# Two transformer layers with attention, pooling, gated feed-forward and RMS norms

A Trainium2 kernel in raw Bass, and a series of changes to it. Each change is traced through the code, then its result is given.

The kernel records the instructions of the PE, DVE, ACT, Pool and SP queues in Python lists, and `finish` emits each list on its engine. Every signalled instruction returns a token, a semaphore with a count, and later instructions wait on the tokens passed to them; `Slots` hands out PSUM banks and SBUF buffers in turn, together with the tokens of their last users. `attend` is a software pipeline over units: at step n it issues the scores of unit n, then the fill functions, the transposes of unit n - 3, the exponential, and the value products of earlier units. In the first layer 32 `kind_a` units are followed by 32 `kind_b` units, and the `PTB` buffers of the second kind lie over the `PTA` buffers of the first. `zeros` clears the blocks that masked units never write, behind the tokens that `now()` collects from the compute queues.

## The inputs

The reference program's inputs, by name, type and shape:

~~~text
x: float32 [1, 512, 1024]
norm_mix_pre: float32 [1, 1024]
w_in: float32 [1, 1024, 1536]
q_norm_a: float32 [1, 64]
k_norm_a: float32 [1, 64]
sink_b: float32 [1, 8]
group_norm_a: float32 [1, 512]
group_norm_b: float32 [1, 512]
w_out: float32 [1, 1024, 1024]
norm_mix_post: float32 [1, 1024]
norm_ffn_pre: float32 [1, 1024]
w_gate: float32 [1, 1024, 2816]
w_up: float32 [1, 1024, 2816]
w_down: float32 [1, 2816, 1024]
norm_ffn_post: float32 [1, 1024]
norm1_g_2: float32 [1, 1024]
w_in_2: float32 [1, 1024, 2056]
b_forget_2: float32 [1, 8]
w_pool_2: float32 [1, 4, 128, 128]
pool_scale_2: float32 [1, 512]
w_out_2: float32 [1, 1024, 1024]
norm2_g_2: float32 [1, 1024]
w_gate_2: float32 [1, 1024, 2816]
w_up_2: float32 [1, 1024, 2816]
w_down_2: float32 [1, 2816, 1024]
final_g_2: float32 [1024]
~~~

## The kernel

This version passes the check below. Parts that the changes do not touch are left out, as marked.

~~~python
import concourse.bass as bass
from concourse import mybir
from contextlib import ExitStack
F32 = mybir.dt.float32
F32R = mybir.dt.float32r
ALU = mybir.AluOpType
ACT = mybir.ActivationFunctionType
AX = mybir.AxisListType
D, S, NT, KD = 1024, 512, 4, 8
HD = 64
FC = 22
EPS = 1e-6
NEG = -1e30
SBUF0 = 16512
O_XN, O_GR, O_ID, O_IDR, O_SM = 0, 16384, 24576, 25088, 25600
O_RAW, RAW_N, RAW_B = 27648, 3, 4160
O_SPL, SPL_N, SPL_B = O_RAW + RAW_N * RAW_B, 4, 8320
O_H = O_SPL + SPL_N * SPL_B
O_Z = O_H + 32768
Z_B = 212832 - O_Z
C_GMIX, C_GN, C_PS, C_SINK, C_BF, C_SEL, C_M, C_QG, C_KG, C_N = 0, 8, 16, 20, 28, 36, 44, 52, 116, 184
class Sem:
    def __init__(self, name, handle):
        self.name, self.handle, self.n = name, handle, 0
class Queue:
    def __init__(self):
        self.items, self.seen, self.sem = [], {}, None
    def wait(self, *after):
        for t in after:
            if t is None:
                continue
            if isinstance(t, list):
                self.wait(*t)
                continue
            sem, n = t
            if self.seen.get(sem.name, 0) < n:
                self.seen[sem.name] = n
                self.items.append((None, sem.handle, n))
    def __call__(self, fn, *after):
        self.wait(*after)
        self.sem.n += 1
        self.items.append((fn, self.sem.handle, 1))
        return (self.sem, self.sem.n)
    def quiet(self, fn, *after):
        self.wait(*after)
        self.items.append((fn, None, 0))
    def dma(self, out, in_, sem, *after):
        self.wait(*after)
        sem.n += 16
        self.items.append((lambda e: e.dma_start(out, in_), sem.handle, 16))
        return (sem, sem.n)
    def last(self):
        return (self.sem, self.sem.n) if self.sem.n else None
    def run(self, eng):
        for fn, sem, n in self.items:
            if fn is None:
                eng.wait_ge(sem, n)
            elif sem is None:
                fn(eng)
            else:
                fn(eng).then_inc(sem, n)
class Slots:
    def __init__(self, slots):
        self.free = [(s, []) for s in slots]
    def take(self):
        return self.free.pop(0)
    def give(self, slot, *tokens):
        self.free.append((slot, list(tokens)))
def build_kernel(nc, a, out):
    ctx = ExitStack()
    def at(name, shape, dtype, off):
        return nc.alloc_sbuf_tensor_at(name, shape, dtype, offset=SBUF0 + off)
    def sem(name):
        return Sem(name, ctx.enter_context(nc.semaphore(name)))
    with ctx:
        sp, pe, dve, act, pool = Queue(), Queue(), Queue(), Queue(), Queue()
        queues = dict(pe=pe, dve=dve, act=act, pool=pool)
        def phase(name):
            for k, q in queues.items():
                q.sem = sem(f"{k}_{name}")
        marks = {}
        def now():
            return [q.last() for q in queues.values()]
        XN = at("XN", [128, NT, D], F32, O_XN)
        GR = at("GR", [128, 2, D], F32, O_GR)
        IDF = at("IDF", [128, 128], F32, O_ID)
        IDR = at("IDR", [128, 128], F32R, O_IDR)
        SMC = at("SMC", [128, C_N], F32, O_SM)
        WRK = at("WRK", [128, 512 - C_N], F32, O_SM + 4 * C_N)
        RAW = at("RAW", [128, RAW_N, RAW_B // 4], F32, O_RAW)
        SPL = at("SPL", [128, SPL_N, 2, SPL_B // 8], F32R, O_SPL)
        HT = at("HT", [128, KD, 2, S], F32R, O_H)
        def z(name, shape, dtype, off):
            n = 4
            for s in shape[1:]:
                n *= s
            assert off % 32 == 0 and off + n <= Z_B, (name, off, n, Z_B)
            return at(name, shape, dtype, O_Z + off)
        PS = ctx.enter_context(nc.psum_tensor("PS", [128, 8 * 512], F32))
        def bank(b, n=512, o=0):
            return PS[:, b * 512 + o:b * 512 + o + n]
        banks = Slots(range(8))
        wcol = [0]
        def work(n):
            c = wcol[0]
            wcol[0] += n
            assert wcol[0] <= 512 - C_N, wcol
            return WRK[:, c:c + n]
        def f(x):
            return x.bitcast(F32)
# ... lines 111 to 118 left out
        def a_copy(o, i, *after, scale=None):
            if scale is None:
                return act(lambda e: e.activation(o, i, ACT.Copy), *after)
            return act(lambda e: e.activation(o, i, ACT.Copy, scale=scale), *after)
# ... lines 123 to 126 left out
        def ts(q, o, x, s1, s2, op0, op1, *after):
            if s2 is None:
                return q(lambda e: e.tensor_scalar(o, x, s1, None, op0), *after)
            return q(lambda e: e.tensor_scalar(o, x, s1, s2, op0, op1), *after)
        def stt(o, x, s, y, op0, op1, *after):
            return dve(lambda e: e.scalar_tensor_tensor(o, x, s, y, op0, op1), *after)
        def copy(q, o, i, *after):
            return q(lambda e: e.tensor_copy(o, i), *after)
        def zero(q, o, *after):
            return q(lambda e: e.memset(o.bitcast(F32), 0.0), *after)
        o_sem = [sem(f"out{i}") for i in range(2 * NT)]
        def finish():
            for s in o_sem:
                sp.wait((s, s.n))
            with nc.Block() as block:
                block.sync(sp.run)
                block.tensor(pe.run)
                block.vector(dve.run)
                block.scalar(act.run)
                block.gpsimd(pool.run)
        class Slot:
# ... lines 148 to 151 left out
        def plan(src, n, slots=None):
            first = len(units)
            for i in range(src.shape[0]):
                if slots is None:
                    slot = ring[turn_of[0] % SPL_N]
                    turn_of[0] += 1
                else:
                    slot = slots[i]
                units.append((src[i], n, slot))
            return first
        raw_sem = [sem(f"raw{i}") for i in range(RAW_N)]
        raw_free = [None] * RAW_N
        loaded, ready, wstate = {}, {}, dict(load=0, split=0)
        def w_load():
            i = wstate["load"]
# ... lines 167 to 170 left out
            r = i % RAW_N
            loaded[i] = sp.dma(RAW[:, r, 0:n], src, raw_sem[r], raw_free[r])
        def w_split():
            i = wstate["split"]
            if i >= len(units) or units[i][2].busy:
                return False
            assert not wstate.get("open")
            wstate["split"] += 1
            _, n, slot = units[i]
# ... lines 180 to 208 left out
        def w_get(i):
            while wstate["split"] <= i:
                assert w_split(), (i, wstate)
            return (units[i][2].hi, units[i][2].lo), ready[i]
# ... lines 213 to 216 left out
        Z_QB, Z_KA, Z_KB, Z_VA, Z_VB, Z_QA = 0, 16384, 24576, 32768, 43008, 53248
        Z_PT, Z_P, Z_MSK, Z_SQ = 69632, 94208, 102400, 103936
        Z_XD, Z_ED = 8192, 40960
        XO = [z(f"XO{n}", [128, 2, 1024], F32R, o) for n, o in enumerate((Z_QA, Z_QA + 8192, Z_KA, Z_VA))]
        XD = [z(f"XD{n}", [128, 2, 1024], F32R, Z_XD + 8192 * n) for n in range(4)]
# ... lines 222 to 224 left out
        U_IN = plan(a["w1a"], 512)
        plan(a["w1"], 1024)
        U_OUT = plan(a["wo1"][0:4], 1024)
        plan(a["wo1"][4:8], 1024, xo)
        U_GU = plan(a["wgu1"], 1024)
# ... lines 230 to 234 left out
        U_DN = plan_down(a["wd1"])
        U_FU = plan(a["wfu"], 1040)
        U_V = plan(a["wv"], 1024)
        U_QK = plan(a["wqk"], 1024)
        U_BAND = plan(a["band"], 1024)
        U_WP = plan(a["wpool"], 512)
# ... lines 241 to 248 left out
        XT = z("XT", [128, KD, S], F32, Z_PT)
# ... lines 250 to 266 left out
        QA = z("QA", [128, 8, S], F32R, Z_QA)
        QB = z("QB", [128, 8, S], F32R, Z_QB)
        QBf = z("QBf", [128, 8, S], F32, Z_QB)
        KA = z("KA", [128, 2, 2, S], F32R, Z_KA)
        KB = z("KB", [128, 2, 2, S], F32R, Z_KB)
        VA = z("VA", [128, NT, 2, 320], F32R, Z_VA)
        VB = z("VB", [128, NT, 2, 320], F32R, Z_VB)
        MSK = z("MSK", [128, 384], F32, Z_MSK)
        SQ = z("SQ", [128, S], F32, Z_SQ)
        TABA = z("TABA", [128, 2, NT, HD], F32, 86016)
        TG = z("TG", [128, 4, NT, HD], F32, 88064)
        TMP = [z("TMP0", [128, 3, S], F32, 92160), z("TMP1", [128, 3, S], F32, Z_PT),
               z("TMP2", [128, 3, S], F32, Z_PT + 6144)]
        ST = [z("ST0", [128, 8, 128], F32R, 98304), z("ST1", [128, 8, 128], F32R, Z_PT + 12288)]
        STB = at("STB", [128, 8, 128], F32R, O_H + 6 * 4096)
        TABB = at("TABB", [128, 2, NT, HD], F32, O_GR + 4096)
        TB2 = at("TB2", [128, S], F32, O_GR + 6144)
        JUNK = GR[:, 0, :]
        MH = work(8)
        ONE = work(2)
# ... lines 287 to 395 left out
        def kv_norm():
# ... lines 397 to 399 left out
            T, KR = TMP[s], TMP[s2][:, 0:2, :].rearrange("p a (i n) -> p (a i) n", n=256)
# ... lines 401 to 545 left out
        LAG = 3
        def zero_blocks(places, keys, *after):
            out_ = []
            for h in (0, 1):
                ks = [set(keys(2 * h)), set(keys(2 * h + 1))]
                js = sorted(ks[0] | ks[1])
                for q in (0, 1):
                    for j in js:
                        if j not in ks[q]:
                            out_ += [zero(pool, x[:, :, j - js[0], q * 128:(q + 1) * 128], *after) for x in places[h]]
            return out_
        def attend(unit, P, fill):
# ... lines 558 to 563 left out
            def step_scores(u):
                kind, p, h, e, i = unit[u]
                mask, sink = kind.get("mask"), kind.get("sink")
                d = st[u]
                n = 128 * len(kind["keys"](i))
                b, free = banks.take()
                t_s = kind["scores"](p, e, i, bank(b, n), free)
                (cols, cfree), (ps, pfree) = ring5.take(), p_slots.take()
                nm, den, rd = (cols[:, c:c + 1] for c in range(3))
                pt = P[:, ps, 0:n]
                if sink is not None:
                    t_sk = copy(pool, P[:, ps, n:n + 1], sink(2 * p + e), pfree, t_nsink)
                if mask is None:
                    t_m = dve(lambda e_: e_.tensor_reduce(nm, bank(b, n), AX.X, ALU.max, negate=True), t_s, cfree)
                    src = bank(b, n)
                else:
                    m, t_mask = mask(i)
                    init = 3e38 if sink is None else nsink[:, 2 * p + e:2 * p + e + 1]
                    t_m = dve(lambda e_: e_.tensor_tensor_reduce(pt, bank(b, n), m, -1.0, init, ALU.add, ALU.min, nm),
                              t_s, cfree, pfree, t_mask, t_nsink)
                    banks.give(b, t_m)
                    src = pt
                if sink is not None:
                    src, t_m = P[:, ps, 0:n + 1], [t_m, t_sk]
                d.update(cols=cols, ps=ps, pt=pt, n=n, src=src, t_m=t_m, nm=nm, den=den, rd=rd, pfree=pfree, b=b)
            def step_exp(u):
                kind, p, h, e, i = unit[u]
                d = st[u]
                nm, den, src = d["nm"], d["den"], d["src"]
                if kind.get("mask") is None:
                    d["e"] = a_fn(d["pt"], src, ACT.Exp, d["t_m"], d["pfree"], bias=nm, accum_out=den)
                    banks.give(d["b"], d["e"])
                else:
                    d["e"] = a_fn(src, src, ACT.Exp, d["t_m"], bias=nm, scale=-1.0, accum_out=den)
# ... lines 598 to 603 left out
            def step_turn(u):
                kind, p, h, e, i = unit[u]
                d = st[u]
                ks = kind["keys"](i)
                j0, j1 = span(kind, h)
                if i % 2 == 0:
                    d["pt_slot"] = kind["pt"][h].take()
                else:
                    d["pt_slot"] = st[u - 1]["pt_slot"]
                PT, free = d["pt_slot"]
                b, bfree = banks.take()
                for c in range(len(ks)):
                    fn = (lambda c: lambda e_: e_.transpose(bank(b, 128, c * 128), d["pt"][:, c * 128:(c + 1) * 128],
                                                            IDF[:, :]))(c)
                    if c == len(ks) - 1:
                        t = pe(fn, d["p"], bfree, t_idf)
                    else:
                        pe.quiet(fn, d["p"], bfree, t_idf)
                p_slots.give(d["ps"], t)
                q = (i % 2) * 128
                dst = lambda hl: PT[:, hl, ks[0] - j0:ks[-1] + 1 - j0, q:q + 128]
                blocks = bank(b, d["n"]).rearrange("p (c d) -> p c d", d=128)
                th = a_copy(dst(0), blocks, t, free)
                tl = tt(dve, dst(1), blocks, f(dst(0)), ALU.subtract, th, free)
                banks.give(b, tl)
                d["t"] = [th, tl]
            def step_pv(u, part):
                kind, p, h, e, i = unit[u]
                j0, j1 = span(kind, h)
                PT = st[u]["pt_slot"][0]
                js = list(range(j0, j1))
                cut_ = (len(js) + 1) // 2
                mine = js[:cut_] if part == 0 else js[cut_:]
                if h == 0 and e == 0 and part == 0:
                    ot[0] = banks.take()
                ob, free = ot[0]
                for j in mine:
                    first = h == 0 and e == 0 and j == j0
                    last = j == j1 - 1
                    t = mm3(bank(ob, 256, h * 256), kind["values"](p, e, j),
                            (PT[:, 0, j - j0, :], PT[:, 1, j - j0, :]), first, last and h == 1 and e == 1,
                            after=[free, st[u]["t"], st[u - 1]["t"], kind["t_v"]], signal=last)
                if part == 1:
                    kind["pt"][h].give(PT, t, st[u]["pt_slot"][1])
                    if h == 1 and e == 1:
                        banks.give(ob, *kind["done"](p, bank(ob), t))
            for n in range(n_units + LAG + 3):
                if n < n_units:
                    step_scores(n)
                if 0 <= n - 1 < n_units:
                    step_norm(n - 1)
                for fn in fill.get(n, ()):
                    fn()
                if 0 <= n - LAG < n_units:
                    step_turn(n - LAG)
                if n < n_units:
                    step_exp(n)
                for lag, part in ((LAG + 1, 0), (LAG + 2, 1)):
                    u = n - lag
                    if 0 <= u < n_units and unit[u][4] % 2 == 1:
                        step_pv(u, part)
        def pairs(kind):
            return [(kind, p, h, e, i) for p in range(4) for h in (0, 1) for e in (0, 1) for i in (2 * h, 2 * h + 1)]
        def mt(k):
            return HT[:, k, 0, :], HT[:, k, 1, :]
        t_mt = [None] * 8
        SQSA = at("SQSA", [128, S], F32, O_GR)
        SQSB = z("SQSB", [128, S], F32, Z_VA + 8192)
        def group_norm_chunk(k0, sqs, sq_state, t_free):
            def done(p, ob, t):
                k = k0 + p
                g = SMC[:, C_GN + k:C_GN + k + 1]
                hi, lo = mt(k)
                th = a_copy(hi, ob, t, t_free, scale=g)
                t_sq = a_fn(sqs if p == 0 else SQ[:, :], ob, ACT.Square, t, sq_state["free"], sq_state.get("sq"))
                tl = stt(lo, ob, g, f(hi), ALU.mult, ALU.subtract, th, t_sq, t_free)
                if p == 0:
                    sq_state["t"] = t_sq
                else:
                    sq_state["t"] = sq_state["sq"] = tt(pool, sqs, sqs, SQ[:, :], ALU.add, t_sq, sq_state["t"])
                t_mt[k] = [th, tl]
                return t_sq, tl
            return done
        def group_rstd(r, sqs, sq_state):
# ... lines 688 to 692 left out
            return rsqrt(r, r, 4, t)
        def qk_scores(Q, K, keys, t_q, t_k):
            def scores(p, e, i, o, free):
                ks = keys(i)
                kk = slice(ks[0] * 128, ks[-1] * 128 + 128)
                q = Q[:, 2 * p + e, tile(i)]
                pe.quiet(mm(o, q, K[:, p // 2, 0, kk], True, False), free, t_q[i], [t_k[j] for j in ks])
                return pe(mm(o, q, K[:, p // 2, 1, kk], False, True))
            return scores
        t_tb2, rope_t = [None], {}
        def rope_piece(i, n):
# ... lines 704 to 708 left out
            if n < 2:
                co = TABB[:, 0, i, :].unsqueeze(1).unsqueeze(1).to_broadcast([128, 2, 2, HD])
                rope_t[i, n] = tt(pool, v(dst), v(src), co, ALU.mult, t_qb[i], t_tabb)
            elif n < 4:
                c2 = slice(0, 4)
                x, y = ((0, 32), (32, 0))[n - 2]
                si = TABB[:, 1, i, x:x + 32].unsqueeze(1).unsqueeze(1).to_broadcast([128, 4, 2, 32])
                rope_t[i, n] = tt(pool, v(tb)[:, :, :, x:x + 32], v(QBf[:, c2, tile(i)])[:, :, :, y:y + 32], si,
                                  ALU.mult, t_qb[i], t_tb2[0], t_tabb)
            else:
                c = slice(2 * (n - 4), 2 * (n - 4) + 2)
# ... lines 720 to 724 left out
        def q_b_round(i):
            R = QBf[:, 4:8, tile(i)].rearrange("p c (h d) -> p c h d", d=HD)
            dst = lambda o: STB[:, :, o:o + HD].rearrange("p (c h) d -> p c h d", h=2)
            th = a_copy(dst(0), R, t_tb2[0], stb[0], t_ht_free)
            stb[0] = [th, tt(dve, dst(HD), R, f(dst(0)), ALU.subtract, th)]
        def q_b_turn(i):
            t, t_qb[i] = turn_halves(STB, stb[0], [QB[:, 0:4, tile(i)], QB[:, 4:8, tile(i)]], (act, act))
            stb[0] = [stb[0], t]
        PTA = [z(f"PTA{n}", [128, 2, NT, 256], F32R, Z_PT + 8192 * n) for n in range(3)]
        PTB = [z(f"PTB{n}", [128, 2, 3, 256], F32R, Z_PT + 6144 * n) for n in range(4)]
        P = z("P", [128, 4, S], F32, Z_P)
        q_a_turn(3)
        pt_a = Slots(PTA)
        for sl in pt_a.free + p_slots.free:
            sl[1].append(now())
        t_msk = sp.dma(MSK[:, :], a["mask"][:, 0:384], c_sem[4])
        t_ht_free = []
        sqa, sqb = dict(free=[]), dict(free=[])
        def start_b():
            parts3[7]()
            w_split()
            q_b_raw()
            t_ht_free.append(pe.last())
            sqa["free"].append(now())
        va = lambda V: (lambda p, e, j: tuple(V[:, j, hl, 64 + 128 * (p // 2) - 64 * e:192 + 128 * (p // 2) - 64 * e]
                                              for hl in (0, 1)))
        keys_a = lambda i: range(NT)
        keys_b = lambda i: range(max(0, i - 1), min(NT - 1, i + 1) + 1)
        pt_b = [Slots(PTB[2:4]), Slots(PTB[0:2])]
        def zeros(kind_pt, keys, h):
            places = [[], []]
            places[h] = [x for x, _ in kind_pt[h].free]
            t = [now(), zero_blocks(places, keys, now())]
            for _, after in kind_pt[h].free:
                after.append(t)
        kind_a = dict(pt=[pt_a, pt_a], keys=keys_a, scores=qk_scores(QA, KA, keys_a, t_qa, t_ka), values=va(VA), t_v=t_va,
                      done=group_norm_chunk(0, SQSA[:, :], sqa, t_ht_free))
        kind_b = dict(pt=pt_b, keys=keys_b, scores=qk_scores(QB, KB, keys_b, t_qb, t_kb), values=va(VB), t_v=t_vb,
                      mask=lambda i: (MSK[:, 128:384] if i == 0 else MSK[:, 0:256] if i == 3 else MSK[:, 0:384], t_msk),
                      sink=lambda h: nsink[:, h:h + 1],
                      done=group_norm_chunk(4, SQSB[:, :], sqb, t_ht_free))
        ra, rb = work(4), work(4)
        t_r = {}
        def stats_a():
            t_r["a"] = group_rstd(ra, SQSA[:, :], sqa)
            for n in range(2):
                t_gr[n] = sp.dma(GR[:, n, :], a["gain"][n].to_broadcast([128, D]), g_sem[n], now())
            sqb["free"].append(pe.last())
            sqb["sq"] = sqa["sq"]
            for slot in xo:
                slot.busy, slot.free = False, pe.last()
        bo = [[None, None] for _ in range(NT)]
        t_o = {}
        def out_part(i, part, ks):
            bo[i][part] = [banks.take() for _ in range(2)]
            for c in range(2):
                for n, (u, k) in enumerate(ks):
                    t_o[i, part, c] = out_unit(i, part, c, u, k, n == 0, n == len(ks) - 1, n == len(ks) - 1)
        def out_unit(i, part, c, u, k, first, last, signal):
            pair, t_w = w_get(u)
            m = mt(k)
            b, free = bo[i][part][c]
            return mm3(bank(b), (m[0][:, tile(i)], m[1][:, tile(i)]), cut(pair, c * 512, 512), first, last,
                       after=[free if first else None, t_w, t_mt[k]], signal=signal)
        def out_3(part, ks):
            i = NT - 1
            if bo[i][part] is None:
                bo[i][part] = [banks.take() for _ in range(2)]
            for u, k in ks:
                for c in range(2):
                    t = t_o[i, part, c] = out_unit(i, part, c, u, k, k % 4 == 0, k % 4 == 3, True)
                w_done(u, t, pump=False)
        half_a = [(U_OUT + k, k) for k in range(4)]
        half_b = [(U_OUT + k, k) for k in range(4, 8)]
        t_gr = [None, None]
        fill = {}
        def put(n, fn):
            fill.setdefault(n, []).append(fn)
        put(0, parts3[6])
        put(1, start_b)
        for i in range(NT):
            for n in range(6):
                put(2 + 7 * i + n, lambda i=i, n=n: rope_piece(i, n))
            put(9 + 7 * i, lambda i=i: q_b_round(i))
            put(11 + 7 * i, lambda i=i: q_b_turn(i))
        put(32 + LAG + 3, stats_a)
        at_step = 34 + LAG + 3
        for n in range(4):
            for fn in w_pieces():
                put(at_step, fn)
                at_step += 1
        put(64 + LAG + 1, lambda: out_part(0, 0, half_a))
        put(32 + LAG, lambda: zeros(pt_b, keys_b, 0))
        put(32 + LAG + 2, lambda: zeros(pt_b, keys_b, 1))
        attend(pairs(kind_a) + pairs(kind_b), P, fill)
        t_attn = now()
        HALF = (slice(0, 512), slice(512, 1024))
        ecols = Slots([work(3) for _ in range(6)])
        def row_rstd(srcs, junk, *after):
            cols, cf = ecols.take()
            sq = [a_fn(junk[:, HALF[c]], src, ACT.Square, t, cf, *after, scale=1.0 / 32, accum_out=cols[:, c:c + 1])
                  for c, (src, t) in enumerate(srcs)]
            t = ts(dve, cols[:, 0:1], cols[:, 0:1], cols[:, 1:2], EPS, ALU.add, ALU.add, *sq)
            return cols, sq, rsqrt(cols[:, 2:3], cols[:, 0:1], 1, t)
        def add_normed(i, srcs, gain, t_gain, E, gap, *after):
            cols, sq, t_r_ = row_rstd(srcs, E[:, 1, :], *after)
            gap()
            read, t_xi = [], []
            for c, (src, t) in enumerate(srcs):
                read.append(stt(E[:, 0, HALF[c]], src, cols[:, 2:3], gain[:, HALF[c]], ALU.mult, ALU.mult,
                                t_r_, sq, t, t_gain, *after))
                t_xi.append(tt(pool if c and i < NT - 1 else dve, XN[:, i, HALF[c]], XN[:, i, HALF[c]], E[:, 0, HALF[c]], ALU.add,
                               read[-1]))
            ecols.give(cols, read)
            return read, t_xi
        def normed(i, t_xi, gain, t_gain, E, gap, *after):
            cols, sq, t_r_ = row_rstd([(XN[:, i, HALF[c]], t_xi[c]) for c in range(2)], E[:, 1, :], *after)
            gap()
            t = [stt(E[:, 1, h], XN[:, i, h], cols[:, 2:3], gain[:, h], ALU.mult, ALU.mult, t_r_, sq, t_gain, *after)
                 for h in HALF]
            ecols.give(cols, t)
            return t
        t_h = [None] * NT
        hbuf = {}
        def turn_h(E, slots):
            def turn_(i):
                s, t_n = hbuf.pop(i)
                toks = []
                for half in range(2):
                    t, t2 = turn(lambda c, half=half: E[:, s, 1, half * 512 + c * 128:half * 512 + (c + 1) * 128],
                                 t_n[half], 4, lambda hl: HT[:, 4 * half:4 * half + 4, hl, tile(i)])
                    toks.append(t2)
                slots.give(s, t)
                t_h[i] = toks
            return turn_
        def no_gap():
            pass
        def both(gaps):
            def run():
                gaps[0]()
                gaps[1]()
            return run
        def tail(m, m3, chain, turn_):
            m(0)
            chain(0, [no_gap, no_gap])
            m(1)
            chain(1, [no_gap, no_gap])
            m(2)
            turn_(0)
            m3[0]()
            def gap():
                turn_(1)
                w_split()
            chain(2, [gap, w_split])
            m3[1]()
            w_split()
            w_split()
            m3[2]()
            m3[3]()
            chain(3, [lambda: turn_(2), no_gap])
        def ffn(u0, G, SG, GP, t_low, t_high, turn_):
            sg, gp = Slots([0, 1]), Slots([0, 1])
            t_g = []
            def products(u, b, free, c0, n, first, last, done, mid=None):
                pair, t_w = w_get(u)
                for k in range(KD):
                    if k == 5 and mid:
                        mid()
                    t = mm3(bank(b, n, c0), cut(pair, k * 128, 128), ht(k, c0, n), first and k == 0, last and k == 7,
                            after=[free, t_w, t_h[c0 // 128:(c0 + n) // 128]], signal=k == 7)
                if done:
                    w_done(u, t)
                return t
            def post(fc, bg, bu, tg, tu):
                t_z = t_low if fc < 11 else t_high
                s, sf = sg.take()
                q, qf = gp.take()
                t = a_fn(SG[:, s, :], bank(bg), ACT.Silu, tg, sf, t_z)
                banks.give(bg, t)
                t2 = tt(dve, GP[:, q, :], SG[:, s, :], bank(bu), ALU.mult, t, tu, qf, t_z)
                sg.give(s, t2)
                banks.give(bu, t2)
                th = a_copy(G[:, fc, 0, :], GP[:, q, :], t2, t_z)
                tl = tt(dve, G[:, fc, 1, :], GP[:, q, :], f(G[:, fc, 0, :]), ALU.subtract, th, t_z)
                gp.give(q, th, tl)
                t_g.append([th, tl])
            bs = [banks.take() for _ in range(4)]
            for n in range(4):
                products(u0 + n, bs[n][0], bs[n][1], 0, 256, True, False, False,
                         mid=(lambda: turn_(3)) if n == 3 else None)
            toks = [products(u0 + n, bs[n][0], None, 256, 256, False, True, True) for n in range(4)]
            for fc in (0, 1):
                post(fc, bs[2 * fc][0], bs[2 * fc + 1][0], toks[2 * fc], toks[2 * fc + 1])
            for fc in range(2, FC):
                (bg, fg), (bu, fu_) = banks.take(), banks.take()
                tg = products(u0 + 2 * fc, bg, fg, 0, 512, True, True, True)
                tu = products(u0 + 2 * fc + 1, bu, fu_, 0, 512, True, True, True)
                post(fc, bg, bu, tg, tu)
            return t_g
        def down(u0, G, t_g):
            bs = [[banks.take() for _ in range(2)] for _ in range(NT)]
            toks = {}
            def products(i, c, u, k, first, last, signal):
                pair, t_w = w_get(u)
                b, free = bs[i][c]
                return mm3(bank(b), (G[:, k, 0, tile(i)], G[:, k, 1, tile(i)]), cut(pair, c * 512, 512), first, last,
                           after=[free if first else None, t_w, t_g[k]], signal=signal)
            for slot in xd:
                slot.busy = True
            for k in range(14):
                for i in range(NT):
                    for c in range(2):
                        t = products(i, c, u0 + k, k, k == 0, False, i == NT - 1 and c == 1)
                if k == 7:
                    for slot in xd:
                        slot.busy, slot.free = False, t
                w_done(u0 + k, t)
                if k >= 10:
                    w_split()
            def m(i):
                for c in range(2):
                    for k in range(14, FC):
                        toks[i, c] = products(i, c, u0 + k, k, False, k == FC - 1, k == FC - 1)
            def m3(ks):
                for k in ks:
                    for c in range(2):
                        t = toks[3, c] = products(3, c, u0 + k, k, False, k == 17, True)
                    w_done(u0 + k, t, pump=False)
            return bs, toks, m, [lambda ks=ks: m3(ks) for ks in ((18, 19), (20, 21), (14, 15), (16, 17))]
        phase("o1")
        E = z("E", [128, 2, 2, D], F32, Z_PT)
        e_slots = Slots([0, 1])
        def chain_o1(i, gaps):
            s, free = e_slots.take()
            after = [free, t_attn]
            srcs = []
            for c, h in enumerate(HALF):
                b = bo[i][0][c][0]
                t = a_copy(E[:, s, 0, h], bank(b), t_o[i, 0, c], t_r["a"], after, scale=ra[:, i:i + 1])
# ... lines 964 to 967 left out
                banks.give(b, t)
                srcs.append((E[:, s, 0, h], t))
            _, t_xi = add_normed(i, srcs, GR[:, 0, :], t_gr[0], E[:, s, :, :], gaps[0], after)
            hbuf[i] = (s, normed(i, t_xi, GR[:, 1, :], t_gr[1], E[:, s, :, :], gaps[1]))
        def m_o1(i):
            if i > 0:
                out_part(i, 0, half_a)
            out_part(i, 1, half_b)
            if i == 0:
                t_r["b"] = group_rstd(rb, SQSB[:, :], sqb)
        turn_o = turn_h(E, e_slots)
        tail(m_o1, [lambda p=p, h=h: out_3(p, (half_a, half_b)[p][2 * h:2 * h + 2]) for p in (0, 1) for h in (0, 1)],
             chain_o1, turn_o)
        phase("f1")
        G = z("G", [128, FC, 2, S], F32R, 8192)
        SG = z("SG", [128, 2, S], F32, 0)
        GP = z("GP", [128, 2, S], F32, 4096)
        t_epi = now()
        t_g = ffn(U_GU, G, SG, GP, [t_attn, t_epi], t_epi, turn_o)
        for n in range(2):
            t_gr[n] = sp.dma(GR[:, n, :], a["gain"][2 + n].to_broadcast([128, D]), g_sem[n], t_epi)
        phase("d1")
        bs, t_dn, m_d, m_d3 = down(U_DN, G, t_g)
        t_dead = now()
        E = z("E2", [128, 2, 2, D], F32, Z_ED)
        e_slots = Slots([0, 1])
        def chain_d1(i, gaps):
            s, free = e_slots.take()
            srcs = [(bank(bs[i][c][0]), t_dn[i, c]) for c in range(2)]
            read, t_xi = add_normed(i, srcs, GR[:, 0, :], t_gr[0], E[:, s, :, :], gaps[0], free, t_dead)
            for c in range(2):
                banks.give(bs[i][c][0], read[c])
            hbuf[i] = (s, normed(i, t_xi, GR[:, 1, :], t_gr[1], E[:, s, :, :], gaps[1]))
        turn_d = turn_h(E, e_slots)
        tail(m_d, m_d3, chain_d1, turn_d)
        phase("p2")
        t_down = now()
        Z_Q2, Z_K2, Z_V2, Z_X, Z_Y, Z_YH, Z_MK2, Z_R = 0, 16384, 32768, 57344, 59392, 61440, 65536, 67584
        Q2 = z("Q2", [128, 4, 2, S], F32R, Z_Q2)
        K2 = z("K2", [128, 4, 2, S], F32R, Z_K2)
        V2 = z("V2", [128, NT, 2, 4, 192], F32R, Z_V2)
        X2 = z("X2", [128, S], F32R, Z_X)
        Y2 = z("Y2", [128, S], F32R, Z_Y)
        YH = z("YH", [128, 2, S], F32R, Z_YH)
        MSK2 = z("MSK2", [128, S], F32, Z_MK2)
        U = z("U", [128, 2, NT, S], F32R, Z_R + 16384)
        Z_L = Z_R + 32768
        LT = z("LT", [128, 4, 32], F32, Z_L)
        ZF = z("ZF", [128, 6, 32], F32, Z_L + 512)
        TRI = z("TRI", [128, S], F32, Z_L + 1280)
        CR = z("CR", [128, S], F32, Z_L + 3328)
        bfu = {}
        def fu(i, mid=None):
            (b0, f0), (b1_, f1) = banks.take(), banks.take()
            for k in range(KD):
                if k == 4 and mid:
                    mid()
                u = U_FU + k // 2
# ... lines 1026 to 1029 left out
                t = mm3(bank(b1_, 256), ht(k, i * 128, 128), cut(pair, o + 264, 256), first, last, after=[f1],
                        signal=last or (i == NT - 1 and k % 2 == 1))
                if i == NT - 1 and k % 2 == 1:
                    w_done(u, t)
            tz = tt(dve, ZF[:, 0, 8 * i:8 * i + 8], bank(b0, 8), SMC[:, C_BF:C_BF + 8], ALU.add, t, t_down, t_smc)
# ... lines 1035 to 1045 left out
        fu(1)
        fu(2, lambda: turn_d(3))
        fu(3)
        t_down = now()
# ... lines 1050 to 1072 left out
        for i in range(NT):
            o = [V2[:, i, hl, :, :].rearrange("p c (s d) -> p c s d", d=HD)[:, :, ::2, :] for hl in (0, 1)]
            src = bank(bv[i][0]).rearrange("p (c s d) -> p c s d", s=2, d=HD)
            th = a_copy(o[0], src, t_v[i], t_down)
            tl = tt(dve, o[1], src, f(o[0]), ALU.subtract, th)
            banks.give(bv[i][0], tl)
            t_v2.append([th, tl])
        TL = z("TL", [128, 2, S], F32, 0)
        CH = z("CH", [128, S], F32R, Z_L + 3328)
        for j in range(NT):
            n = S - 128 * j
            t = pe(mm(PS[rows, cb * 512 + 128 * j:cb * 512 + S], LT[:, j, :], TRI[:, 0:n], j == 0, j == NT - 1),
                   t_lf, t_c[0], cfree)
        crow = PS[rows, cb * 512:cb * 512 + S]
        hi, lo, w2 = CH[rows, :], TL[rows, 0, :], TL[rows, 1, :]
# ... lines 1088 to 1091 left out
        for dst, c in ((X2, C_M), (Y2, C_M + 3)):
            col = [SMC[rows, c + q:c + q + 1] for q in range(3)]
            ta = ts(dve, w2, lo, col[1], col[2], ALU.mult, ALU.add, tl, t_xy)
            t_xy.append(stt(dst[rows, :], f(hi), col[0], w2, ALU.mult, ALU.add, ta, t_x0))
        t_q2, t_k2 = [None] * 4, [None] * 4
        for n in range(8):
# ... lines 1098 to 1107 left out
                     t_down)
            banks.give(b, tl)
            (t_k2 if isk else t_q2)[p] = [th, tl]
        t_ht_free = pe.last()
        phase("c")
        P = z("P2", [128, 4, S], F32, Z_R)
        PTC = [[z(f"PTC{n}", [128, 2, 2, 256], F32R, Z_R + 8192 + 4096 * n) for n in range(2)],
               [z(f"PTC{n}", [128, 2, NT, 256], F32R, Z_R + 8192 * n) for n in (2, 3)]]
        pt_c = [Slots(x) for x in PTC]
        for sl in p_slots.free:
            sl[1].append(now())
        t_pl, t_xp = [None] * 4, [[None, None] for _ in range(NT)]
        def band(g):
            (gen, t_gen), (fst, t_fst) = w_get(U_BAND), w_get(U_BAND + 1)
            b, free = banks.take()
            ch = slice(g * 128, g * 128 + 128)
            mm3(bank(b, 256), (U[:, 0, 0, ch], U[:, 1, 0, ch]), cut(fst, g * 256, 256), True, False,
                after=[free, t_fst, t_u])
            for i in range(1, NT):
                n = 256 if i < NT - 1 else 128
                rhs = gen[0][:, g * 256:g * 256 + n]
# ... lines 1129 to 1164 left out
        def pick(h, *after):
            o, y = YH[rows, h % 2, :], f(Y2[rows, :])
            t_yh[h % 2] = ts(pool, o, y, SMC[rows, C_SEL + h:C_SEL + h + 1], 1.0, ALU.mult, ALU.mult, t_xy, t_x0,
                             *after)
        keys_c = lambda i: range(i + 1)
        def scores_c(p, e, i, o, free):
            n = 128 * (i + 1)
            r = slice(64 * e, 64 * e + 64)
            mm3(o, (Q2[r, p, 0, tile(i)], Q2[r, p, 1, tile(i)]), (K2[r, p, 0, 0:n], K2[r, p, 1, 0:n]), True, False,
                after=[free, t_q2[p], t_k2[p]])
            t = pe(mm(o, X2[:, tile(i)], YH[:, e, 0:n], False, True), t_yh[e])
            if i == NT - 1 and p < 3:
                pick(2 * p + 2 + e, t)
            return t
        def pair_c(p, ob, t):
            hi, lo = mt(p)
            th = a_copy(hi, ob, t, t_pl)
            tl = tt(dve, lo, ob, f(hi), ALU.subtract, th, t_pl)
            t_mt[p] = [th, tl]
            return [tl]
        pick(0)
        pick(1)
        for n in range(2):
            t_gr[n] = sp.dma(GR[:, n, :], a["gain"][4 + n].to_broadcast([128, D]), g_sem[n], t_down)
        zeros(pt_c, keys_c, 0)
        kind_c = dict(pt=pt_c, keys=keys_c, scores=scores_c, mask=lambda i: (MSK2[:, S - 128 * (i + 1):], t_c[1]),
                      values=lambda p, e, j: tuple(V2[:, j, hl, p, 64 * e:64 * e + 128] for hl in (0, 1)),
                      t_v=[t_v2, t_x0], done=pair_c)
        fill = {}
        put(0, lambda: band(0))
        put(1, lambda: band(1))
        put(1, lambda: band(2))
        put(2, lambda: band(3))
        for g in range(4):
            put(3 + g, lambda g=g: pool_mix(g))
        for g in range(8):
            put(8 + 2 * g, lambda g=g: out_pool(g))
        for at_step in (4, 5, 6):
            put(at_step, w_split)
        at_step = 23
        for n in range(4):
            put(at_step, w_split)
            at_step += 3
        put(4, lambda: zeros(pt_c, keys_c, 1))
        attend(pairs(kind_c), P, fill)
        t_attn = now()
        phase("o2")
        E = z("E3", [128, 2, 2, D], F32, Z_R)
        e_slots = Slots([0, 1])
        bs = [[banks.take() for _ in range(2)] for _ in range(NT)]
        t_o2 = {}
        def m_o2(i, ks=range(4), by_unit=False):
            for c, k in ([(c, k) for k in ks for c in range(2)] if by_unit else [(c, k) for c in range(2) for k in ks]):
                u = U_OUT2 + 4 + k
                pair, t_w = w_get(u)
                m = mt(k)
                b, free = bs[i][c]
                t = t_o2[i, c] = mm3(bank(b), (m[0][:, tile(i)], m[1][:, tile(i)]), cut(pair, c * 512, 512), k == 0,
                                     k == 3, after=[free if k == 0 else None, t_w, t_mt[k]],
                                     signal=k == 3 or by_unit)
                if by_unit and c == 1:
                    w_done(u, t, pump=False)
        def add_plain(i, t, bs_i):
            outs = []
            for c, h in enumerate(HALF):
                outs.append(tt(dve, XN[:, i, h], XN[:, i, h], bank(bs_i[c][0]), ALU.add, t[i, c], t_xp[i][c]))
                banks.give(bs_i[c][0], outs[-1])
            return outs
        def chain_o2(i, gaps):
            s, free = e_slots.take()
            t_xi = add_plain(i, t_o2, bs[i])
            hbuf[i] = (s, normed(i, t_xi, GR[:, 0, :], t_gr[0], E[:, s, :, :], both(gaps), free, t_attn))
        turn_o2 = turn_h(E, e_slots)
        tail(m_o2, [lambda k=k: m_o2(3, (k,), True) for k in range(4)], chain_o2, turn_o2)
        phase("f2")
        t_epi = now()
        t_g = ffn(U_GU2, G, SG, GP, [t_attn, t_epi], t_epi, turn_o2)
        phase("d2")
        bs, t_dn, m_d, m_d3 = down(U_DN2, G, t_g)
        t_dead = now()
        E = z("E4", [128, 2, 2, D], F32, Z_ED)
        e_slots = Slots([0, 1])
        def chain_d2(i, gaps):
            s, free = e_slots.take()
            t_xi = add_plain(i, t_dn, bs[i])
            t_n = normed(i, t_xi, GR[:, 1, :], t_gr[1], E[:, s, :, :], both(gaps), free, t_dead)
            e_slots.give(s, [sp.dma(out[0, tile(i), h], E[:, s, 1, h], o_sem[2 * i + c], t_n[c])
                             for c, h in enumerate(HALF)])
        tail(m_d, m_d3, chain_d2, lambda i: None)
        finish()
def pack(inputs):
    import numpy as np
# ... lines 1257 to 1333 left out
def kernel(**inputs):
# ... lines 1335 to 1339 left out
    aps = {name[3:]: nc.dram_tensor(name, v.shape, _mybir.dt.from_np(v.dtype), kind="ExternalInput").ap()
           for name, v in arrays.items()}
    out = nc.dram_tensor("out_0", (1, S, D), F32, kind="ExternalOutput").ap()
# ... lines 1343 to 1346 left out
~~~

## The check

Each version is built for the chip and then run in the instruction-level simulator with its race detector on. The run must end, and the outputs must be finite and agree with the reference within bounds. A version can fail by a data race (a PSUM bank conflict among them), a semaphore race, a deadlock, NaN or inf, wrong values, a read of memory that it has not written, or a refusal by the build. The simulator fills memory that was never written with NaN and refuses most reads of bytes that still belong to an earlier tile.

## Change 1, to the kernel above

This one passes the check and is taken as given; later changes start from it.

~~~diff
--- before.py
+++ after.py
@@ -66,7 +66,7 @@
         return self.free.pop(0)
     def give(self, slot, *tokens):
         self.free.append((slot, list(tokens)))
-def build_kernel(nc, a, out):
+def build_kernel(nc, a, out, stop=None, dump=None):
     ctx = ExitStack()
     def at(name, shape, dtype, off):
         return nc.alloc_sbuf_tensor_at(name, shape, dtype, offset=SBUF0 + off)
~~~

## Change 2, on top of change 1

~~~diff
--- before.py
+++ after.py
@@ -135,7 +135,10 @@
         def zero(q, o, *after):
             return q(lambda e: e.memset(o.bitcast(F32), 0.0), *after)
         o_sem = [sem(f"out{i}") for i in range(2 * NT)]
-        def finish():
+        def finish(loc=None):
+            if loc is not None:
+                for n, (name, ap) in enumerate(dump.items()):
+                    sp.dma(out[name], ap(loc), o_sem[n], now())
             for s in o_sem:
                 sp.wait((s, s.n))
             with nc.Block() as block:
@@ -647,7 +650,7 @@
                     kind["pt"][h].give(PT, t, st[u]["pt_slot"][1])
                     if h == 1 and e == 1:
                         banks.give(ob, *kind["done"](p, bank(ob), t))
-            for n in range(n_units + LAG + 3):
+            for n in range(n_units + LAG + 4):
                 if n < n_units:
                     step_scores(n)
                 if 0 <= n - 1 < n_units:
@@ -658,7 +661,7 @@
                     step_turn(n - LAG)
                 if n < n_units:
                     step_exp(n)
-                for lag, part in ((LAG + 1, 0), (LAG + 2, 1)):
+                for lag, part in ((LAG + 2, 0), (LAG + 3, 1)):
                     u = n - lag
                     if 0 <= u < n_units and unit[u][4] % 2 == 1:
                         step_pv(u, part)
@@ -807,17 +810,19 @@
                 put(2 + 7 * i + n, lambda i=i, n=n: rope_piece(i, n))
             put(9 + 7 * i, lambda i=i: q_b_round(i))
             put(11 + 7 * i, lambda i=i: q_b_turn(i))
-        put(32 + LAG + 3, stats_a)
-        at_step = 34 + LAG + 3
+        put(32 + LAG + 4, stats_a)
+        at_step = 34 + LAG + 4
         for n in range(4):
             for fn in w_pieces():
                 put(at_step, fn)
                 at_step += 1
         put(64 + LAG + 1, lambda: out_part(0, 0, half_a))
-        put(32 + LAG, lambda: zeros(pt_b, keys_b, 0))
-        put(32 + LAG + 2, lambda: zeros(pt_b, keys_b, 1))
+        put(32 + LAG + 1, lambda: zeros(pt_b, keys_b, 0))
+        put(32 + LAG + 3, lambda: zeros(pt_b, keys_b, 1))
         attend(pairs(kind_a) + pairs(kind_b), P, fill)
         t_attn = now()
+        if stop == "attnB":
+            return finish(locals())
         HALF = (slice(0, 512), slice(512, 1024))
         ecols = Slots([work(3) for _ in range(6)])
         def row_rstd(srcs, junk, *after):
@@ -978,6 +983,9 @@
         turn_o = turn_h(E, e_slots)
         tail(m_o1, [lambda p=p, h=h: out_3(p, (half_a, half_b)[p][2 * h:2 * h + 2]) for p in (0, 1) for h in (0, 1)],
              chain_o1, turn_o)
+        if stop == "out1":
+            turn_o(3)
+            return finish(locals())
         phase("f1")
         G = z("G", [128, FC, 2, S], F32R, 8192)
         SG = z("SG", [128, 2, S], F32, 0)
@@ -986,6 +994,8 @@
         t_g = ffn(U_GU, G, SG, GP, [t_attn, t_epi], t_epi, turn_o)
         for n in range(2):
             t_gr[n] = sp.dma(GR[:, n, :], a["gain"][2 + n].to_broadcast([128, D]), g_sem[n], t_epi)
+        if stop == "gu1":
+            return finish(locals())
         phase("d1")
         bs, t_dn, m_d, m_d3 = down(U_DN, G, t_g)
         t_dead = now()
@@ -1000,6 +1010,9 @@
             hbuf[i] = (s, normed(i, t_xi, GR[:, 1, :], t_gr[1], E[:, s, :, :], gaps[1]))
         turn_d = turn_h(E, e_slots)
         tail(m_d, m_d3, chain_d1, turn_d)
+        if stop == "d1":
+            turn_d(3)
+            return finish(locals())
         phase("p2")
         t_down = now()
         Z_Q2, Z_K2, Z_V2, Z_X, Z_Y, Z_YH, Z_MK2, Z_R = 0, 16384, 32768, 57344, 59392, 61440, 65536, 67584
@@ -1208,6 +1221,8 @@
         put(4, lambda: zeros(pt_c, keys_c, 1))
         attend(pairs(kind_c), P, fill)
         t_attn = now()
+        if stop == "attn2":
+            return finish(locals())
         phase("o2")
         E = z("E3", [128, 2, 2, D], F32, Z_R)
         e_slots = Slots([0, 1])
@@ -1236,6 +1251,9 @@
             hbuf[i] = (s, normed(i, t_xi, GR[:, 0, :], t_gr[0], E[:, s, :, :], both(gaps), free, t_attn))
         turn_o2 = turn_h(E, e_slots)
         tail(m_o2, [lambda k=k: m_o2(3, (k,), True) for k in range(4)], chain_o2, turn_o2)
+        if stop == "out2":
+            turn_o2(3)
+            return finish(locals())
         phase("f2")
         t_epi = now()
         t_g = ffn(U_GU2, G, SG, GP, [t_attn, t_epi], t_epi, turn_o2)
~~~

This change adds optional early exits that dump tensors, runs each `step_pv` one step later, and moves `stats_a`, the `w_pieces` and both `zeros(pt_b, ...)` calls one step later. Two things are to be checked: whether each `zeros(pt_b, ...)` call still finds both slots of its half in `free` before `step_turn` takes one, and whether `stats_a` still follows the last `kind_a` `done`.

`pairs(kind_a)` supplies units 0 to 31, so unit 32 is the first of `kind_b`, and `step_turn(n - LAG)` turns it at n = 35. There `kind["pt"][h].take()` pops `PTB[2]`. `put(32 + LAG + 1, ...)` runs the first `zeros` at n = 36, where `places[h] = [x for x, _ in kind_pt[h].free]` lists `PTB[3]` alone. The second `zeros`, at n = 38, precedes `step_turn(36)` at n = 39 and finds both of its slots.

Unit 32 has keys 0 and 1, unit 33 keys 0 to 2. The turns therefore leave columns 0:128 of block 2 to `zero_blocks`, and in `PTB[2]` nothing fills them. `step_pv(33, 1)` at n = 39 reads all 256 columns of that block. Its hi half starts 14336 bytes past `Z_PT`, inside `PTA[1]` (8192 to 16384), so the read meets bytes of an earlier tensor.

The last `kind_a` `done` comes from `step_pv(31, 1)` at n = 37, and `stats_a` runs at n = 39. That order holds; the uncleared block is what breaks the version.

Verdict: it reads memory that it has not written, or goes out of bounds.

Result: the version read memory that it had not written, or went out of bounds.

~~~text
RuntimeError: Attempt to read data for sbuf tensor PTB2_93 (id: 50) accessed memory that's potentially conflicting with
  - PTA1_89 (line 72, 
~~~

## Change 3, on top of change 1

~~~diff
--- before.py
+++ after.py
@@ -135,7 +135,10 @@
         def zero(q, o, *after):
             return q(lambda e: e.memset(o.bitcast(F32), 0.0), *after)
         o_sem = [sem(f"out{i}") for i in range(2 * NT)]
-        def finish():
+        def finish(loc=None):
+            if loc is not None:
+                for n, (name, ap) in enumerate(dump.items()):
+                    sp.dma(out[name], ap(loc), o_sem[n], now())
             for s in o_sem:
                 sp.wait((s, s.n))
             with nc.Block() as block:
@@ -647,7 +650,7 @@
                     kind["pt"][h].give(PT, t, st[u]["pt_slot"][1])
                     if h == 1 and e == 1:
                         banks.give(ob, *kind["done"](p, bank(ob), t))
-            for n in range(n_units + LAG + 3):
+            for n in range(n_units + LAG + 4):
                 if n < n_units:
                     step_scores(n)
                 if 0 <= n - 1 < n_units:
@@ -658,7 +661,7 @@
                     step_turn(n - LAG)
                 if n < n_units:
                     step_exp(n)
-                for lag, part in ((LAG + 1, 0), (LAG + 2, 1)):
+                for lag, part in ((LAG + 2, 0), (LAG + 3, 1)):
                     u = n - lag
                     if 0 <= u < n_units and unit[u][4] % 2 == 1:
                         step_pv(u, part)
@@ -807,8 +810,8 @@
                 put(2 + 7 * i + n, lambda i=i, n=n: rope_piece(i, n))
             put(9 + 7 * i, lambda i=i: q_b_round(i))
             put(11 + 7 * i, lambda i=i: q_b_turn(i))
-        put(32 + LAG + 3, stats_a)
-        at_step = 34 + LAG + 3
+        put(32 + LAG + 4, stats_a)
+        at_step = 34 + LAG + 4
         for n in range(4):
             for fn in w_pieces():
                 put(at_step, fn)
@@ -818,6 +821,8 @@
         put(32 + LAG + 2, lambda: zeros(pt_b, keys_b, 1))
         attend(pairs(kind_a) + pairs(kind_b), P, fill)
         t_attn = now()
+        if stop == "attnB":
+            return finish(locals())
         HALF = (slice(0, 512), slice(512, 1024))
         ecols = Slots([work(3) for _ in range(6)])
         def row_rstd(srcs, junk, *after):
@@ -978,6 +983,9 @@
         turn_o = turn_h(E, e_slots)
         tail(m_o1, [lambda p=p, h=h: out_3(p, (half_a, half_b)[p][2 * h:2 * h + 2]) for p in (0, 1) for h in (0, 1)],
              chain_o1, turn_o)
+        if stop == "out1":
+            turn_o(3)
+            return finish(locals())
         phase("f1")
         G = z("G", [128, FC, 2, S], F32R, 8192)
         SG = z("SG", [128, 2, S], F32, 0)
@@ -986,6 +994,8 @@
         t_g = ffn(U_GU, G, SG, GP, [t_attn, t_epi], t_epi, turn_o)
         for n in range(2):
             t_gr[n] = sp.dma(GR[:, n, :], a["gain"][2 + n].to_broadcast([128, D]), g_sem[n], t_epi)
+        if stop == "gu1":
+            return finish(locals())
         phase("d1")
         bs, t_dn, m_d, m_d3 = down(U_DN, G, t_g)
         t_dead = now()
@@ -1000,6 +1010,9 @@
             hbuf[i] = (s, normed(i, t_xi, GR[:, 1, :], t_gr[1], E[:, s, :, :], gaps[1]))
         turn_d = turn_h(E, e_slots)
         tail(m_d, m_d3, chain_d1, turn_d)
+        if stop == "d1":
+            turn_d(3)
+            return finish(locals())
         phase("p2")
         t_down = now()
         Z_Q2, Z_K2, Z_V2, Z_X, Z_Y, Z_YH, Z_MK2, Z_R = 0, 16384, 32768, 57344, 59392, 61440, 65536, 67584
@@ -1208,6 +1221,8 @@
         put(4, lambda: zeros(pt_c, keys_c, 1))
         attend(pairs(kind_c), P, fill)
         t_attn = now()
+        if stop == "attn2":
+            return finish(locals())
         phase("o2")
         E = z("E3", [128, 2, 2, D], F32, Z_R)
         e_slots = Slots([0, 1])
@@ -1236,6 +1251,9 @@
             hbuf[i] = (s, normed(i, t_xi, GR[:, 0, :], t_gr[0], E[:, s, :, :], both(gaps), free, t_attn))
         turn_o2 = turn_h(E, e_slots)
         tail(m_o2, [lambda k=k: m_o2(3, (k,), True) for k in range(4)], chain_o2, turn_o2)
+        if stop == "out2":
+            turn_o2(3)
+            return finish(locals())
         phase("f2")
         t_epi = now()
         t_g = ffn(U_GU2, G, SG, GP, [t_attn, t_epi], t_epi, turn_o2)
~~~

This change adds optional early exits, runs each `step_pv` one step later, and moves `stats_a` and the `w_pieces` one step later, leaving the `zeros` calls at their steps. Two things are to be checked: whether `stats_a` still follows the last `kind_a` `done`, and whether the `now()` in each `zeros(pt_b, ...)` call covers every `step_pv` read of the `PTA` bytes being cleared.

With `((LAG + 2, 0), (LAG + 3, 1))`, `step_pv(31, 1)` runs at n = 37 and calls the last `kind_a` `done`. `put(32 + LAG + 4, stats_a)` runs at n = 39, and the first `kind_b` `done`, from unit 39, at n = 45. `stats_a` stays between them.

`zeros(pt_b, keys_b, 0)` still runs in the fill of n = 35. `step_pv(29, 0)` was issued at n = 34, but `step_pv(29, 1)` comes after the fill in step 35, beyond the PE token in `now()`. Units 28 and 29 are pair 14 on three slots, so they use `PTA[2]`, bytes 16384 to 24576 of `Z_PT`. Part 1 reads blocks 2 and 3; lo block 3 is bytes 23552 to 24576. `PTB[3]` starts at 18432, and its cleared block 2, columns 0:128, has its lo half at 18432 + 3072 + 2048 = 23552, up to 24064. The Pool memset writes there without waiting for that matmul.

`zeros(pt_b, keys_b, 1)` at n = 37 has the same gap against `step_pv(31, 1)`, but its memsets stand later on the Pool queue. The first gap is met first, as a data race.

Verdict: it fails with a data race.

Result: the version failed with a data race.

~~~text
RaceCondition: Single-core race (core 0)
WRITE(PTB3_94) without proper synchronization with prior op READ(PTA2_90) which is PE instruction #765, but this WRITE is only synchronized with PE instructions through #758.
Prior Instruction I-1663 :  PE Matmult out=[dt.float32@PS_set+3840:[[4096, 128], [1, 256]]] in=[dt.float32r@PTA2_90_set+1792:[[2048, 128], [1, 256]], dt.float32r@VA_72_set+2112:[[2560, 128], [1, 128]]] start_tensor_calc=False stop_tensor_calc=False tile_size=(128, 128) tile_position=(0, 0) 
Current Instruction I-11068 :  PL Memset out=[dt.float32@PTB3_94_set+512:[[1536, 128], [768, 2], [1, 128]]] mode=Const constant=0  update:S[pool_p1]++1
~~~

## Change 4, on top of change 1

~~~diff
--- before.py
+++ after.py
@@ -135,7 +135,10 @@
         def zero(q, o, *after):
             return q(lambda e: e.memset(o.bitcast(F32), 0.0), *after)
         o_sem = [sem(f"out{i}") for i in range(2 * NT)]
-        def finish():
+        def finish(loc=None):
+            if loc is not None:
+                for n, (name, ap) in enumerate(dump.items()):
+                    sp.dma(out[name], ap(loc), o_sem[n], now())
             for s in o_sem:
                 sp.wait((s, s.n))
             with nc.Block() as block:
@@ -647,7 +650,7 @@
                     kind["pt"][h].give(PT, t, st[u]["pt_slot"][1])
                     if h == 1 and e == 1:
                         banks.give(ob, *kind["done"](p, bank(ob), t))
-            for n in range(n_units + LAG + 3):
+            for n in range(n_units + LAG + 4):
                 if n < n_units:
                     step_scores(n)
                 if 0 <= n - 1 < n_units:
@@ -658,10 +661,11 @@
                     step_turn(n - LAG)
                 if n < n_units:
                     step_exp(n)
-                for lag, part in ((LAG + 1, 0), (LAG + 2, 1)):
-                    u = n - lag
-                    if 0 <= u < n_units and unit[u][4] % 2 == 1:
-                        step_pv(u, part)
+                for lag, part in ((1, 0), (2, 1)):
+                    for d in (1, 0):
+                        u = n - LAG - lag - d
+                        if 0 <= u < n_units and unit[u][4] % 2 == 1 and unit[u][0]["late"] == d:
+                            step_pv(u, part)
         def pairs(kind):
             return [(kind, p, h, e, i) for p in range(4) for h in (0, 1) for e in (0, 1) for i in (2 * h, 2 * h + 1)]
         def mt(k):
@@ -757,9 +761,9 @@
             t = [now(), zero_blocks(places, keys, now())]
             for _, after in kind_pt[h].free:
                 after.append(t)
-        kind_a = dict(pt=[pt_a, pt_a], keys=keys_a, scores=qk_scores(QA, KA, keys_a, t_qa, t_ka), values=va(VA), t_v=t_va,
+        kind_a = dict(late=0, pt=[pt_a, pt_a], keys=keys_a, scores=qk_scores(QA, KA, keys_a, t_qa, t_ka), values=va(VA), t_v=t_va,
                       done=group_norm_chunk(0, SQSA[:, :], sqa, t_ht_free))
-        kind_b = dict(pt=pt_b, keys=keys_b, scores=qk_scores(QB, KB, keys_b, t_qb, t_kb), values=va(VB), t_v=t_vb,
+        kind_b = dict(late=1, pt=pt_b, keys=keys_b, scores=qk_scores(QB, KB, keys_b, t_qb, t_kb), values=va(VB), t_v=t_vb,
                       mask=lambda i: (MSK[:, 128:384] if i == 0 else MSK[:, 0:256] if i == 3 else MSK[:, 0:384], t_msk),
                       sink=lambda h: nsink[:, h:h + 1],
                       done=group_norm_chunk(4, SQSB[:, :], sqb, t_ht_free))
@@ -818,6 +822,8 @@
         put(32 + LAG + 2, lambda: zeros(pt_b, keys_b, 1))
         attend(pairs(kind_a) + pairs(kind_b), P, fill)
         t_attn = now()
+        if stop == "attnB":
+            return finish(locals())
         HALF = (slice(0, 512), slice(512, 1024))
         ecols = Slots([work(3) for _ in range(6)])
         def row_rstd(srcs, junk, *after):
@@ -978,6 +984,9 @@
         turn_o = turn_h(E, e_slots)
         tail(m_o1, [lambda p=p, h=h: out_3(p, (half_a, half_b)[p][2 * h:2 * h + 2]) for p in (0, 1) for h in (0, 1)],
              chain_o1, turn_o)
+        if stop == "out1":
+            turn_o(3)
+            return finish(locals())
         phase("f1")
         G = z("G", [128, FC, 2, S], F32R, 8192)
         SG = z("SG", [128, 2, S], F32, 0)
@@ -986,6 +995,8 @@
         t_g = ffn(U_GU, G, SG, GP, [t_attn, t_epi], t_epi, turn_o)
         for n in range(2):
             t_gr[n] = sp.dma(GR[:, n, :], a["gain"][2 + n].to_broadcast([128, D]), g_sem[n], t_epi)
+        if stop == "gu1":
+            return finish(locals())
         phase("d1")
         bs, t_dn, m_d, m_d3 = down(U_DN, G, t_g)
         t_dead = now()
@@ -1000,6 +1011,9 @@
             hbuf[i] = (s, normed(i, t_xi, GR[:, 1, :], t_gr[1], E[:, s, :, :], gaps[1]))
         turn_d = turn_h(E, e_slots)
         tail(m_d, m_d3, chain_d1, turn_d)
+        if stop == "d1":
+            turn_d(3)
+            return finish(locals())
         phase("p2")
         t_down = now()
         Z_Q2, Z_K2, Z_V2, Z_X, Z_Y, Z_YH, Z_MK2, Z_R = 0, 16384, 32768, 57344, 59392, 61440, 65536, 67584
@@ -1187,7 +1201,7 @@
         for n in range(2):
             t_gr[n] = sp.dma(GR[:, n, :], a["gain"][4 + n].to_broadcast([128, D]), g_sem[n], t_down)
         zeros(pt_c, keys_c, 0)
-        kind_c = dict(pt=pt_c, keys=keys_c, scores=scores_c, mask=lambda i: (MSK2[:, S - 128 * (i + 1):], t_c[1]),
+        kind_c = dict(late=1, pt=pt_c, keys=keys_c, scores=scores_c, mask=lambda i: (MSK2[:, S - 128 * (i + 1):], t_c[1]),
                       values=lambda p, e, j: tuple(V2[:, j, hl, p, 64 * e:64 * e + 128] for hl in (0, 1)),
                       t_v=[t_v2, t_x0], done=pair_c)
         fill = {}
@@ -1208,6 +1222,8 @@
         put(4, lambda: zeros(pt_c, keys_c, 1))
         attend(pairs(kind_c), P, fill)
         t_attn = now()
+        if stop == "attn2":
+            return finish(locals())
         phase("o2")
         E = z("E3", [128, 2, 2, D], F32, Z_R)
         e_slots = Slots([0, 1])
@@ -1236,6 +1252,9 @@
             hbuf[i] = (s, normed(i, t_xi, GR[:, 0, :], t_gr[0], E[:, s, :, :], both(gaps), free, t_attn))
         turn_o2 = turn_h(E, e_slots)
         tail(m_o2, [lambda k=k: m_o2(3, (k,), True) for k in range(4)], chain_o2, turn_o2)
+        if stop == "out2":
+            turn_o2(3)
+            return finish(locals())
         phase("f2")
         t_epi = now()
         t_g = ffn(U_GU2, G, SG, GP, [t_attn, t_epi], t_epi, turn_o2)
~~~

This change adds optional early exits and a `late` key by which `step_pv` runs one step later for `kind_b` and `kind_c`, and at its earlier step for `kind_a`. Two things are to be checked: whether `zeros(pt_b, ...)` still follows every `kind_a` read of the shared `PTA` bytes, and whether `ot[0]` and the `pt` slots serve one use at a time where the kinds meet.

With `u = n - LAG - lag - d`, a `kind_a` unit u runs its parts at n = u + 4 and u + 5, a `late=1` unit at u + 5 and u + 6. `PTA` slots go round, so the last reads are `PTA[1]` by unit 27 at n = 32, `PTA[2]` by unit 29 at n = 34 and `PTA[0]` by unit 31 at n = 36. `PTB[2:4]` lies over `PTA[1]` and `PTA[2]` and is cleared at n = 35; `PTB[0:2]` lies over `PTA[0]` and `PTA[1]` and is cleared at n = 37. Each `now()` includes that step's score product, issued behind those reads, and the Trainium skill's TensorE page has matmuls complete in program order. The clears follow the reads.

`ot[0]` is given back at n = 36 by unit 31 and taken at n = 38 by unit 33. The slots of `pt_b[0]` are taken at n = 35 and 37, returned at 39 and 41, and taken again at 43 and 45. For `pt_c[0]` the steps are 3 and 5, 7 and 9, 11 and 13. The loop reaches n = 70, past the last part at 69. Each use ends before the next begins.

Verdict: it passes the check.

Result: the version passed the check.
